# A change to a kernel

A Trainium2 kernel in raw Bass. Each change is traced through the code before it is run; then its result is given, and at the end why.

## The inputs

From the reference program:

~~~python
D_MODEL = 1024
BATCH = 1
SEQ = 256
DEPTH = 2
RMS_EPS = 1e-6
Q_BLOCK = 128
MLA_HEADS = 4
MLA_NOPE = 64
MLA_ROPE = 32
MLA_V = 64
MLA_Q_LORA = 256
MLA_KV_LORA = 128
MLA_WIDTH = MLA_HEADS * MLA_V
ROPE_THETA = 10000.0
GDN_HEADS = 4
GDN_DK = 128
GDN_DV = 128
GDN_CONV = 4
GDN_CHUNK = 64
GDN_WIDTH = GDN_HEADS * GDN_DV
MOBA_HEADS = 4
MOBA_DH = 64
MOBA_BLOCK = 256
MOBA_TOPK = 3
MOBA_WIDTH = MOBA_HEADS * MOBA_DH
T5_BUCKETS = 32
T5_MAX_DIST = 2048
MIX_WIDTH = MLA_WIDTH + GDN_WIDTH + MOBA_WIDTH
IN_SIZES = (
    MLA_Q_LORA, MLA_KV_LORA, MLA_ROPE, MLA_WIDTH,
    GDN_HEADS * GDN_DK, GDN_HEADS * GDN_DK, GDN_WIDTH, GDN_WIDTH,
    GDN_HEADS, GDN_HEADS,
    MOBA_WIDTH, MOBA_WIDTH, MOBA_WIDTH, MOBA_WIDTH,
)
IN_COLS = sum(IN_SIZES)
DEPTH_2 = 4
N_MIXERS = 3
PLE_DIM = 256
D_FF = 2816
EPS = 1e-6
HG_HEADS = 8
HG_DK = D_MODEL // HG_HEADS
HG_DV = D_MODEL // HG_HEADS
HG_CHUNK = 64
ML_HEADS = 4
ML_DQK = D_MODEL // 2 // ML_HEADS
ML_DV = D_MODEL // ML_HEADS
def setup_inputs(seed=0):
    out = dict(first_inputs(seed))
    for name, value in second_inputs(seed + 1).items():
        if name != "x":
            out[name + "_2"] = value
    return out
def setup_inputs(seed=0):
    import zlib
    import numpy as np
    out = dict(_drawn_inputs(seed))
    spreads = {}
    factors = {'norm_w': 3.719,
     'mla_q_norm': 8.0,
     'mla_kv_norm': 8.0,
     'gdn_norm_w': 6.54,
     'hg_lower_bounds_2': 2.766,
     'hg_g_norm_2': 4.325,
     'ml_norm_2': 7.71,
     'sw_q_norm_2': 8.0,
     'sw_k_norm_2': 8.0,
     'sw_sinks_2': 178.112}
    for name, (base, spread) in spreads.items():
        noise = np.random.default_rng([zlib.crc32(name.encode()), seed]).standard_normal(out[name].shape)
        drawn = base * np.exp(spread * noise) if base else spread * noise
        out[name] = __import__('jax').numpy.asarray(drawn.astype(out[name].dtype))
    for name, factor in factors.items():
        out[name] = (out[name] * factor).astype(out[name].dtype)
    return out
~~~

## The kernel

This version passes the check below. Parts that the changes do not touch are left out, as marked.

~~~python
import numpy as np
from contextlib import ExitStack
import concourse.bass as bass
from concourse import mybir
F32 = mybir.dt.float32
F32R = mybir.dt.float32r
ALU = mybir.AluOpType
ACT = mybir.ActivationFunctionType
AX = mybir.AxisListType
P = 128
S = 256
TT = S // P
D = 1024
KD = D // P
# ... lines 15 to 17 left out
NS = 6
# ... lines 19 to 22 left out
AHEAD = NS - 1
EPS = 1e-6
ARENA = 15500
class Signal:
    def __init__(self, k, name):
        self.sem = k.ctx.enter_context(k.nc.semaphore(name))
        self.n = 0
    def up(self):
        self.n += 1
        return self.sem, 1
# ... lines 33 to 35 left out
    def made(self, back=0):
        return self.sem, max(self.n - back, 0)
    def at(self, value):
        return self.sem, value
class Kernel:
    def __init__(self, nc, ctx, n_chunks):
        self.nc, self.ctx = nc, ctx
        self.n_chunks = n_chunks
        self.used = 0
        self.signals = {}
    def sb(self, name, shape, dt=F32):
        return self.ctx.enter_context(self.nc.sbuf_tensor(name, shape, dt))
# ... lines 48 to 56 left out
    def hi(self, act, c, i=0):
        if c >= self.n_chunks:
            return
        s, r = c % NS, c % NR
        act.wait_ge(self.w_loaded[r].sem, 16 * (c // NR + 1) + i * 16 * (TURN // NR))
        if c >= NS:
            act.wait_ge(self.chunk_done.sem, c - NS + 1 + i * TURN)
        act.activation(self.w_hi[:, s, :], self.w_raw[:, r, :], ACT.Copy).then_inc(self.w_hi_ready.sem, 1)
# ... lines 65 to 109 left out
class Arena:
    def __init__(self, buf, size):
        self.buf, self.size = buf, size
        self.clear()
    def clear(self):
        self.at, self.parts = 0, {}
    def __call__(self, name, width):
        if name not in self.parts:
            assert self.at + width <= self.size, (name, self.at + width)
            self.parts[name] = self.buf[:, self.at:self.at + width]
# ... lines 120 to 127 stand in the diff
        k.norms += 1
        self.n = k.norms
        b = 1 - k.cur
        self.b, self.hi, self.lo, self.free = b, k.xh[b], k.xl[b], k.read_until[b]
        self.h0, self.l0 = k("xn_hi_ready").n, k("xn_lo_ready").n
    def split_hi(self, act, m, at):
        if m == 0 and self.free:
            act.wait_ge(*self.k.chunk_done.at(self.free))
        act.wait_ge(*at)
        act.activation(self.hi[:, m, :], self.k.x[:, m, :], ACT.Copy, scale=self.gain[:, m:m + 1])\
           .then_inc(*self.k("xn_hi_ready").up())
    def split_lo(self, dve, m):
        dve.wait_ge(*self.k("xn_hi_ready").at(self.h0 + m + 1))
        dve.scalar_tensor_tensor(out=self.lo[:, m, :], in0=self.k.x[:, m, :], scalar=self.gain[:, m:m + 1],
                                 in1=self.hi[:, m, :], op0=ALU.mult, op1=ALU.subtract)\
# ... lines 143 to 149 stand in the diff
        dve.tensor_tensor(xn[:, 0:4, :], xn[:, 0:4, :], xn[:, 4:8, :], ALU.add).then_inc(*k("square_step").up())
        dve.wait_ge(*k("square_step").made())
        dve.tensor_tensor(xn[:, 0:2, :], xn[:, 0:2, :], xn[:, 2:4, :], ALU.add).then_inc(*k("square_step").up())
# ... lines 153 to 159 stand in the diff
def fold_six(k, dve, n, a, squares, folded):
    step = k("square_step")
    if n == 0:
        dve.wait_ge(*squares)
        dve.tensor_tensor(a[:, 0:2, :], a[:, 0:2, :], a[:, 2:4, :], ALU.add).then_inc(*step.up())
    elif n == 1:
        dve.wait_ge(*squares)
        dve.wait_ge(*step.made())
        dve.tensor_tensor(a[:, 0:2, :], a[:, 0:2, :], a[:, 4:6, :], ALU.add).then_inc(*step.up())
    else:
        dve.wait_ge(*step.made())
# ... lines 171 to 177 stand in the diff
    half = lambda a, j: a[:, 4 * j:4 * j + 4, :]
    @block.scalar
    def _(act):
# ... lines 181 to 187 stand in the diff
    def _(dve):
        if ahead:
            k.lo(dve, late[1][0])
        if adds is not None:
# ... lines 192 to 200 left out
class Inner:
    def __init__(self, k, gain, outer):
        self.k, self.gain = k, gain
        self.squares = k.arena.buf[:, 0:KD * S].rearrange("p (m t) -> p m t", m=KD)
        self.rows = k.arena.buf[:, KD * S:(KD + 1) * S]
        @k.block.vector
        def _(dve):
            dve.tensor_tensor(k.both_gains[:, :], gain, outer, ALU.mult).then_inc(*k("both_gains_ready").up())
# ... lines 209 to 211 left out
    def fold_step(self, dve, n):
        fold_six(self.k, dve, n, self.squares, self.k("inner_square_made").at((4, 6, 6)[n]), "inner_folded")
# ... lines 214 to 222 left out
    def root(self, pool):
        k, step = self.k, self.k("inner_step")
        pool.tensor_tensor(k.inner_col[:, :], k.mean_sq[:, :], k.powers[:, 0:TT], ALU.pow).then_inc(*step.up())
        for a, b, op in ((k.inner_col, k.inner_col, ALU.mult), (k.outer_col, k.inner_sq, ALU.mult),
                         (k.outer_col, k.eps, ALU.add), (k.outer_col, k.powers[:, 0:TT], ALU.pow)):
            pool.wait_ge(*step.made())
            pool.tensor_tensor(k.outer_col[:, :], a[:, :], b[:, :], op).then_inc(*step.up())
        pool.wait_ge(*step.made())
# ... lines 231 to 237 stand in the diff
        mm.then_inc(*k("inner_rows").up())
    def to_x(self, dve):
        k = self.k
        dve.wait_ge(*k("inner_rows").at(1))
        dve.tensor_copy(self.rows, k.ps_sum[:, 0:S]).then_inc(*k("inner_ready").up())
        dve.wait_ge(*k("inner_ready").made())
# ... lines 244 to 254 stand in the diff
            mm = pe.matmul(k.ps_sum[:, tt:tt + 1], k.xn[:, m, tt * P:(tt + 1) * P], k.ones[:, 0:1],
                           start=(m == 0 and tt == 0), stop=(m == tiles[-1]), skip_group_check=True)
# ... lines 257 to 297 stand in the diff
    def tiles(eng, tile, last=None):
        for t in range(3):
            tile(t, 0)
# ... lines 301 to 310 left out
    def _(pe):
# ... lines 312 to 321 left out
        def first():
# ... lines 323 to 338 left out
            for j in range(KD - 2):
                low(j)
# ... lines 341 to 347 stand in the diff
            if t == 1:
                pe.wait_ge(*free[1])
            if t >= 2:
                pe.wait_ge(*hr.at(b0 + t - 1 + STEP * i))
            for n, c in enumerate((at_g(t), at_g(t) + 1)):
                k.wait_chunk(pe, c, i)
                for j in range(KD):
# ... lines 355 to 362 stand in the diff
            down(t - 1, at_g(t) + 2, i)
        tiles(pe, tile, lambda: down(FT - 1, c0 + 3 * FT - 1, 0))
    @block.scalar
    def _(act):
        def tile(t, i):
# ... lines 368 to 376 stand in the diff
            act.activation(k.s[:, t % 2, :], k.ps_gu[t % 2][:, 0:S], ACT.Silu).then_inc(silu.sem, 1)
            if 1 <= t < FT - 1:
                k.hi(act, g + 2 + AHEAD, i)
            act.wait_ge(*hr.at(b0 + t + 1 + STEP * i))
            act.activation(k.h_hi[:, t % 2, :], k.h[:, t % 2, :], ACT.Copy).then_inc(hh.sem, 1)
            if t == FT - 1:
                k.hi(act, g + 2 + AHEAD)
        tiles(act, tile)
    @block.vector
    def _(dve):
# ... lines 387 to 395 stand in the diff
            dve.tensor_tensor(gu, gu, k.rstd[:, :].unsqueeze(1).to_broadcast([P, 2, S]), ALU.mult).then_inc(sc.sem, 1)
            dve.wait_ge(*silu.at(b0 + t + 1 + STEP * i))
# ... lines 398 to 401 left out
            if 1 <= t < FT - 1:
                k.lo(dve, g + 2 + AHEAD, i)
            dve.wait_ge(*hh.at(b0 + t + 1 + STEP * i))
            dve.tensor_tensor(k.h_lo[:, t % 2, :], k.h[:, t % 2, :], k.h_hi[:, t % 2, :], ALU.subtract)\
               .then_inc(hl.sem, 1)
# ... lines 407 to 413 stand in the diff
    k("acc_bank_done").n += KD // 2 - 1
    k.used += 3 * FT
    k.late = ([k.used - 1 + AHEAD], [k.used - 2 + AHEAD, k.used - 1 + AHEAD])
    k.gu_read, k.slot = [hr.made()] * 2, 0
    residual(k, 0.5)
def residual(k, scale):
    xr = k("x_ready")
    before = xr.made()
    def add(dve, j):
# ... lines 423 to 428 left out
        dve.scalar_tensor_tensor(out=k.x[:, 2 * j:2 * j + 2, :], in0=k.ps_acc[:, j, :].rearrange("p (m t) -> p m t", m=2),
                                 scalar=scale, in1=k.x[:, 2 * j:2 * j + 2, :],
                                 op0=ALU.mult, op1=ALU.add).then_inc(xr.sem, 1)
# ... lines 432 to 436 left out
def split_p(k, layer):
    ph, pl = k("p_hi_ready"), k("p_lo_ready")
    @k.block.gpsimd
    def _(pool):
# ... lines 441 to 443 left out
        pool.tensor_copy(k.h_hi[:, 2:4, :], k.p_all[:, layer, :, :]).then_inc(*ph.up())
        pool.wait_ge(*ph.made())
        pool.tensor_tensor(k.h_lo[:, 2:4, :], k.p_all[:, layer, :, :], k.h_hi[:, 2:4, :], ALU.subtract).then_inc(*pl.up())
def ple(k, layer, next_gain):
# ... lines 448 to 455 left out
    free = k.gu_read
    gc = lambda m: c0 + 2 + m
# ... lines 458 to 465 stand in the diff
    def _(pe):
        pe.wait_ge(*pl.made())
# ... lines 468 to 478 left out
            pe.wait_ge(*free[m])
        for j in range(KD):
# ... lines 481 to 494 stand in the diff
            for j in range(KD):
                mm = k.products(pe, out(m), gc(m) % NS, j * P, P,
                                xn_hi[:, j, :], xn_lo[:, j, :], j == 0, j == KD - 1)
# ... lines 498 to 507 stand in the diff
            act.wait_ge(*scaled.at(z0 + m + 1))
            if m >= 2:
                act.wait_ge(*prod.at(r0 + m - 1))
            act.activation(k.s[:, m % 2, :], out(m), ACT.Sigmoid).then_inc(*gate.up())
            if m and nxt:
                nxt.split_hi(act, m - 1, after[m - 1])
                nxt.square(act, m - 1, after[m - 1])
# ... lines 515 to 526 stand in the diff
            dve.tensor_tensor(out(m), out(m), k.rstd[:, :], ALU.mult).then_inc(*scaled.up())
            if m < KD - 1:
                k.lo(dve, c0 + 3 + m + AHEAD)
            if m and nxt:
                nxt.split_lo(dve, m - 1)
            if nxt and m in (5, 7):
                nxt.fold_step(dve, m // 2 - 2)
            dve.wait_ge(*gate.at(g0 + m + 1))
            if m >= 2:
                dve.wait_ge(*after[m - 2])
            dve.tensor_tensor(k.h[:, m % 2, :], k.s[:, m % 2, :], proj(m), ALU.mult).then_inc(*prod.up())
            dve.wait_ge(*prod.at(r0 + m + 1))
# ... lines 539 to 545 stand in the diff
    k.gu_read, k.slot = [gate.at(g0 + KD - 1 + n) for n in range(2)], 0
    if nxt:
        nxt.made()
# ... lines 549 to 553 left out
def setup(nc, ctx, io, n_chunks, n_vec, n_const=1):
# ... lines 555 to 567 left out
    k.xn = k.sb("xn", [P, KD, S])
    k.cur, k.read_until, k.p_read = 1, [0, 0], 0
    k.rstd = k.sb("rstd", [P, S])
    k.rcol = k.sb("rstd_columns", [P, TT])
    k.mean_sq = k.sb("mean_square_columns", [P, TT])
    k.powers = k.sb("powers", [P, 2 * TT])
    k.latent_col = k.sb("latent_columns", [P, 2 * TT])
    k.eps = k.sb("eps", [P, TT])
# ... lines 576 to 582 stand in the diff
    k.ones = k.sb("ones", [P, P])
    k.p_all = k.sb("p_all", [P, 4, 2, S])
    k.t5b = k.p_all[:, :, :, :].rearrange("p a b t -> p (a b) t").rearrange("p (q h) t -> p q h t", q=2)
# ... lines 586 to 599 left out
    k.ps_sum = ctx.enter_context(nc.psum_tensor("ps_sum", [P, 2 * S], F32))
# ... lines 601 to 607 left out
def start(k, io):
# ... lines 609 to 611 left out
    def _(sp):
        k.load(sp, 0)
        sp.dma_start(k.vec[:, :], io["vec"]).then_inc(*k("gains_loaded").up_dma())
        for h in range(2):
            half = slice(h * KD // 2, (h + 1) * KD // 2)
            sp.dma_start(k.x[:, half, :], io["x"][:, half, :]).then_inc(*k(f"x_loaded{h}").up_dma())
# ... lines 618 to 629 left out
    def _(pool):
# ... lines 631 to 634 left out
        pool.memset(k.ones[:, :], 1.0).then_inc(*k("ones_ready").up())
    k.x_at = [k(f"x_loaded{m // 4}").made() for m in range(KD)]
def first_norm(k, gain):
    block = k.block
    t = Norm(k, gain, squares=2)
    at, squares = k.x_at, k("square_made")
    @block.scalar
    def _(act):
        act.wait_ge(*k("gains_loaded").made())
        act.wait_ge(*k("ones_ready").made())
        k.hi(act, 0)
        for m in range(4):
            t.split_hi(act, m, at[m])
        k.hi(act, 1)
        for m in range(4, KD):
            t.split_hi(act, m, at[m])
# ... lines 651 to 657 stand in the diff
    def _(dve):
        k.lo(dve, 0)
        for m in range(3):
# ... lines 661 to 672 left out
CONSTS = {}
# ... lines 674 to 678 left out
    at = sum(p.shape[1] for p in _parts)
# ... lines 680 to 718 left out
def con(k, name, a=0, b=None):
    lo, hi = CONSTS[name]
# ... lines 721 to 723 left out
def project(k, tiles, kt=KD, first=False, scaled=True, with_rstd=False, side=False, again=False, beside=None, before=None, banks=None, later=False, hi_done=False, within=None, alone=0):
    block, made, up = tools(k)
# ... lines 726 to 739 left out
    def reads(engine, eng, split):
        for t, (who, rows, width, work) in enumerate(tiles):
# ... lines 742 to 745 left out
            if t == 0 and with_rstd:
# ... lines 747 to 750 left out
                else:
                    take_rstd(k, eng)
                    eng.wait_ge(*k("rstd_ready").at(k.norms))
# ... lines 754 to 767 left out
            elif engine == "dve" and scaled:
                assert not rows
                eng.tensor_tensor(ps[:, 0:S], ps[:, 0:S], k.rstd[:, :], ALU.mult).then_inc(*sc.up())
# ... lines 771 to 878 left out
def project_rows(k, dst, cols, wide):
    block, made, up = tools(k)
# ... lines 881 to 905 left out
    def _(dve):
# ... lines 907 to 909 left out
        for tt in range(TT):
# ... lines 911 to 913 left out
    if not wide:
        k.gu_taken(b, made("product_read_dve"))
# ... lines 916 to 923 stand in the diff
        self.split_lo(pair)
    def split_hi(self, pair):
        k = self.k
        if not self.at:
            self.b = b = 1 - k.cur
            self.hi, self.lo, self.free = k.xh[b], k.xl[b], k.read_until[b]
        hi, tiles = self.hi, slice(2 * pair, 2 * pair + 2)
        y_at, first = k.y_at[pair], not self.at
        @k.block.scalar
        def _(act):
# ... lines 934 to 936 left out
            act.activation(hi[:, tiles, :], k.xn[:, tiles, :], ACT.Copy).then_inc(*k("xn_hi_ready").up())
        self.at[pair] = k("xn_hi_ready").made(), None
    def split_lo(self, pair):
        k, hi, lo = self.k, self.hi, self.lo
        tiles, hi_at = slice(2 * pair, 2 * pair + 2), self.at[pair][0]
# ... lines 942 to 946 left out
        self.at[pair] = hi_at, k("xn_lo_ready").made()
# ... lines 948 to 959 left out
    def units(self, pe, n):
        k = self.k
        now, self.left = self.left[:n], self.left[n:]
        for t, j in now:
# ... lines 964 to 966 left out
            k.products(pe, self.bank(t), (self.c0 + t) % NS, j * P, P, self.hi[:, j, :], self.lo[:, j, :], first, False)
    def finish(self, pairs):
# ... lines 969 to 971 left out
        k.cur, k.xn_hi, k.xn_lo = self.b, self.hi, self.lo
        pr = k("product_read_dve")
# ... lines 974 to 980 stand in the diff
            for pair in pairs:
                pe.wait_ge(*self.at[pair][0])
                for j in (2 * pair, 2 * pair + 1):
                    for t in range(4):
                        k.with_hi(pe, self.bank(t), (c0 + t) % NS, j * P, P, hi[:, j, :], self.begin(pe, t))
# ... lines 986 to 1014 left out
        def fold(dve, n):
            nxt.fold_step(dve, n)
            if inner:
                inner.fold_step(dve, n)
        @k.block.vector
        def _(dve):
            k.lo_for(dve, c0)
            for t in range(KD):
                dve.wait_ge(*k.chunk_done.at(c0 + t + 1))
                dve.tensor_tensor(k.x[:, t, :], k.x[:, t, :], self.bank(t), ALU.add).then_inc(pr.sem, 1)
                if t:
                    nxt.split_lo(dve, t - 1)
                if 0 < t < KD - 2:
                    k.lo_for(dve, c0 + t)
                if t == 5:
                    fold(dve, 0)
# ... lines 1031 to 1037 stand in the diff
        nxt.made()
        k.inner = inner
        return at[4:]
class Attention:
    def __init__(self, k, n, q, kk, v, scale, bias, gate, y0, slopes=None, sink=None):
        self.k, self.q, self.kk, self.v, self.scale, self.bias = k, q, kk, v, scale, bias
        self.gate, self.y0, self.slopes, self.sink = gate, y0, slopes, sink
        A, H = k.arena, 4
        heads = lambda name, w: A(name, H * w).rearrange("p (h t) -> p h t", h=H)
        self.logit = [heads(f"logit{n % 2}_{tq}", P * (tq + 1)) for tq in range(2)]
        self.pt0, self.pt1 = heads("pt0", S), heads("pt1", P)
        small = A(f"att_columns{n % 2}", 6 * H)
        self.col = lambda what, tq: small[:, (2 * what + tq) * H:(2 * what + tq + 1) * H]
        self.ps = k.ps_acc[:, :, :].rearrange("p (q j) (h t) -> p q (j h) t", q=2, h=2)
        self.scores_at, self.exp_at = [None] * 2, [None] * 2
    def scores(self):
        block, made, up = tools(self.k)
# ... lines 1055 to 1067 left out
    def weights(self):
        block, made, up = tools(self.k)
        for tq in range(2):
# ... lines 1071 to 1074 left out
            def _(dve):
                dve.wait_ge(*self.scores_at[tq])
                dve.wait_ge(*made("transposed"))
                if self.slopes is None:
                    dve.scalar_tensor_tensor(out=L, in0=ps[:, tq, :, 0:K], scalar=self.scale, in1=self.bias(tq),
                                             op0=ALU.mult, op1=ALU.add).then_inc(*up("logits_ready"))
# ... lines 1081 to 1104 left out
    def values(self, fill=((), (), ())):
        k = self.k
        block, made, up = tools(k)
        H = 4
        pt0, pt1 = self.pt0, self.pt1
        for tq in range(2):
# ... lines 1111 to 1113 left out
            def _(dve):
                dve.wait_ge(*self.exp_at[tq])
                if self.sink is not None:
                    dve.tensor_tensor(total, total, es, ALU.add).then_inc(*up("row_sum_ready"))
# ... lines 1118 to 1125 left out
            def _(pe):
                if tq == 0:
                    k.gu_free(pe, 0)
                    k.gu_free(pe, 1)
                    pe.wait_ge(*made("misc_free"))
# ... lines 1131 to 1153 left out
        def _(eng):
# ... lines 1155 to 1158 left out
            else:
                eng.tensor_copy(pt1, misc).then_inc(*up("misc_free"))
# ... lines 1161 to 1186 left out
    block, made, up = tools(k)
# ... lines 1188 to 1219 left out
def first_layer(k, v, out, meanwhile=None, between=None):
    if meanwhile is not None:
        first_norm(k, v[:, 0:8])
    block, made, up = tools(k)
    H, TAPS, G = 4, 4, 8
    buf, ident = k.arena.buf, con(k, "ident")
    at = lambda a, n, w=S: buf[:, a:a + n * w].rearrange("p (m t) -> p m t", m=n)
# ... lines 1227 to 1243 left out
    latent_gain, conv_w, gain, a_log, dt_bias = v[:, 8:11], v[:, 11:59], v[:, 59:60], v[:, 60:64], v[:, 64:68]
# ... lines 1245 to 1267 left out
    def run(*named, later=False, hi_done=False):
# ... lines 1269 to 1280 left out
        def beside(eng, engine, i, read):
# ... lines 1282 to 1285 left out
            if engine == "act":
                eng.wait_ge(*read)
                eng.activation(qkv[:, t, :], raw[:, b, 0:S], ACT.Copy, scale=w(0)).then_inc(tap.sem, 1)
                return
            eng.wait_ge(*tap.at(n))
            for j in range(1, TAPS):
                if j > 1:
                    eng.wait_ge(*cd.made())
                eng.scalar_tensor_tensor(out=qkv[:, t, :], in0=raw[:, b, j:j + S], scalar=w(j), in1=qkv[:, t, :],
                                         op0=ALU.mult, op1=ALU.add).then_inc(*cd.up())
            conv_at[t] = tap_end[b] = cd.made()
        c = k.used
        at = project(k, plain, beside=beside, before=before, banks=[bank(b) for b, _ in named], later=later,
                     hi_done=hi_done)
# ... lines 1300 to 1310 left out
    def conv_silu(first, end):
        last = max((conv_at[t] for t in range(first, end)), key=lambda w: w[1])
        @block.scalar
        def _(act):
            act.wait_ge(*last)
            act.activation(flat(qkv[:, first:end, :]), flat(qkv[:, first:end, :]), ACT.Silu).then_inc(*up("conv_silu_ready"))
# ... lines 1317 to 1336 left out
    def _(act):
        k.hi_for(act, c0)
        act.wait_ge(*made("product_read_dve"))
        act.activation(sq, cq, ACT.Square).then_inc(*up("square_ready"))
        act.preload_act_table_set("natural_log_exp_and_others")
    @block.vector
    def _(dve):
# ... lines 1344 to 1346 left out
        dve.tensor_tensor(misc, k.ps_acc[:, 0, 0:S], k.rstd[:, :], ALU.mult).then_inc(*up("acc_read"))
    run(("g0", 4))
    @block.tensor
    def _(pe):
        pe.wait_ge(*made("square_ready"))
        pe.wait_ge(*made("misc_free"))
# ... lines 1353 to 1367 left out
    def _(dve):
# ... lines 1369 to 1373 left out
        dve.tensor_copy(ba, k.ps_acc[:, 1, 0:S].rearrange("p (t c) -> p t c", t=TT)[:, :, 0:8]).then_inc(*up("acc_read"))
# ... lines 1375 to 1402 left out
    def _(act):
        act.wait_ge(*gate_args)
        act.activation(low, low, ACT.Exp).then_inc(*up("gate_exp"))
# ... lines 1406 to 1408 left out
        act.activation(low, low, ACT.Ln, bias=1.0).then_inc(*up("gate_exp"))
# ... lines 1410 to 1435 left out
    def _(dve):
# ... lines 1437 to 1439 left out
        dve.scalar_tensor_tensor(out=g, in0=aa, scalar=0.0, in1=low, op0=ALU.max, op1=ALU.add).then_inc(*gate_step.up())
        dve.tensor_scalar(beta, beta, 1.0, None, ALU.add).then_inc(*gate_step.up())
# ... lines 1442 to 1490 left out
    def _(dve):
# ... lines 1492 to 1498 left out
        dve.tensor_tensor(qh[64:96, :, :], qh[64:96, :, :], t1[64:96, :, :], ALU.add).then_inc(*up("att_operands"))
# ... lines 1500 to 1521 left out
    def silu_gate(dst, at):
        @block.scalar
        def _(act):
            act.wait_ge(*at)
            act.activation(dst, dst, ACT.Silu).then_inc(*up("gate_ready"))
# ... lines 1527 to 1544 left out
    def _(act):
        act.wait_ge(*made("conv_silu_ready"))
        act.wait_ge(*scored)
        act.activation(sq_k, flat(qkv[:, 4:8, :]), ACT.Square).then_inc(*up("square_ready"))
# ... lines 1549 to 1558 left out
    def _(act):
        act.wait_ge(*made("conv_silu_ready"))
        act.activation(sq_q, flat(qkv[:, 0:4, :]), ACT.Square).then_inc(*up("square_ready"))
# ... lines 1562 to 1565 left out
    for n, (squares, root, a) in enumerate(halves):
# ... lines 1567 to 1577 left out
    def _(act):
        act.wait_ge(*made("y_ready"))
        act.wait_ge(*made("t5_stored"))
        for n, (squares, root, a) in enumerate(halves):
# ... lines 1582 to 1584 left out
        for n, (squares, root, a) in enumerate(halves):
            act.wait_ge(*k("acc_read").made(1 - n))
            act.activation(root, root, ACT.Exp, scale=-0.5).then_inc(*up("rs_step"))
# ... lines 1588 to 1609 left out
    def _(dve):
        dve.wait_ge(*made("gate_columns_ready"))
        dve.tensor_copy(gc, ps_gc[:, 0:G])
        dve.tensor_scalar(ngc, ps_gc[:, 0:G], -1.0, None, ALU.mult).then_inc(*up("misc_free"))
        dve.wait_ge(*made("misc_free"))
# ... lines 1615 to 1619 left out
    def _(act):
# ... lines 1621 to 1623 left out
        act.activation(acc_flat, grow[:, 4 * P:8 * P], ACT.Exp).then_inc(*up("acc_read"))
# ... lines 1625 to 1653 left out
    half = lambda t, g: four(t)[:, 4 * g:4 * g + 4, :]
# ... lines 1655 to 1694 left out
    def _(act):
        act.wait_ge(*z_at)
        act.activation(flat(z), flat(z), ACT.Silu).then_inc(*up("gate_ready"))
# ... lines 1698 to 1719 left out
    def _(dve):
# ... lines 1721 to 1726 left out
        for g in range(2):
            dve.tensor_tensor(half(U, g), eye, half(Lm[0], g), ALU.subtract).then_inc(*ur[g].up())
# ... lines 1729 to 1962 left out
    block, made, _ = tools(k)
# ... lines 1964 to 2011 left out
    at = np.cumsum([0, 256, 128, 32, 256, 512, 512, 512, 512, 4, 4, 256, 256, 256, 256])
# ... lines 2013 to 2025 left out
def columns(v):
# ... lines 2027 to 2034 left out
    block, made, up = tools(k)
# ... lines 2036 to 2066 left out
class Levels:
    def __init__(self, k, g, plain, q, kk, f, f2, at0, at1, rotation):
        self.k, self.rotation = k, rotation
        part = lambda t: t[:, g * CH:(g + 1) * CH]
        self.plain, self.q, self.kk = part(plain), part(q), part(kk)
        self.heads = slice(4 * g, 4 * g + 4)
        self.at0, self.at1 = at0, at1
        self.totals, at = [part(f)], g * CH
        for lv in range(1, LEVELS):
            w = CH >> lv
            self.totals.append(f2[:, at:at + w])
            at += w
        self.f = part(f)
        self.q_at = self.k_at = self.copied = None
        self.operands = [None] * LEVELS
        self.product = {}
# ... lines 2083 to 2092 left out
        up, made = self.k("q_decayed").up, self.k("q_decayed").made
# ... lines 2094 to 2177 left out
        z, zn, at = self.operands[lv]
# ... lines 2179 to 2182 left out
        _, ps, at = self.product[lv]
# ... lines 2184 to 2197 left out
        _, ps, at = self.product["across"]
# ... lines 2199 to 2217 left out
        _, ps, at = self.product["turned"]
# ... lines 2219 to 2229 left out
def hgrn(k, g_norm, lb, out):
    block, made, up = tools(k)
    A = k.arena
# ... lines 2233 to 2276 left out
    def value_rows(c):
        half, j0 = c // 4, c % 4 * 2
# ... lines 2279 to 2478 left out
    block, made, up = tools(k)
# ... lines 2480 to 2490 left out
def mlstm(k, b_if, norm_g, out):
    block, made, up = tools(k)
    A = k.arena
# ... lines 2494 to 2498 left out
    squares = A("squares", KD * S)
# ... lines 2500 to 2510 left out
    step, exp, turned = k("mlstm_gate_step"), k("mlstm_gate_exp"), k("mlstm_gates_turned")
# ... lines 2512 to 2525 left out
    def gate_steps(eng, engine, t, read):
        if engine == "dve":
            if t == 1:
                eng.wait_ge(*turned.at(1))
                eng.tensor_tensor(gates[:, 0:2, :], k.ps_misc[:, 0:S].rearrange("p (t c) -> p t c", t=TT)[:, :, 0:8],
                                  b_if.unsqueeze(1).to_broadcast([P, 2, 8]), ALU.add).then_inc(step.sem, 1)
            if t == 2:
# ... lines 2533 to 2535 left out
                eng.tensor_scalar(view(low), gates[:, 0:2, 4:8], -CAP, None, ALU.mult).then_inc(step.sem, 1)
            if t == 3:
                eng.wait_ge(*step.at(2))
                eng.tensor_scalar(neg, fg, 0.0, None, ALU.min)
                eng.tensor_tensor(low, fg, low, ALU.min).then_inc(step.sem, 1)
        else:
            if t == 3:
                eng.wait_ge(*step.at(1))
                eng.activation(raw, raw, ACT.Tanh, scale=1.0 / CAP).then_inc(exp.sem, 1)
                eng.preload_act_table_set("natural_log_exp_and_others")
            if t == 4:
                eng.wait_ge(*step.at(3))
                eng.activation(low, low, ACT.Exp).then_inc(exp.sem, 1)
                eng.wait_ge(*exp.at(2))
                eng.activation(low, low, ACT.Ln, bias=1.0).then_inc(exp.sem, 1)
    project(k, [("mul", False, P, m(den, 0))] + [("mul", False, P, m(q, h)) for h in range(H)],
            first=True, with_rstd=True, beside=gate_steps, within=turn_gates)
    step.n, exp.n = 3, 3
# ... lines 2554 to 2565 left out
    def _(dve):
        dve.wait_ge(*made("gate_columns_ready"))
        dve.tensor_copy(fc, k.ps_misc[:, 0:8])
        dve.tensor_tensor(rc, k.ps_misc[:, 0:8], ig, ALU.add).then_inc(*up("misc_free"))
    project(k, [("mul", False, P, m(kt, 2))])
    @block.tensor
    def _(pe):
        pe.wait_ge(*made("misc_free"))
# ... lines 2574 to 2609 left out
    def exponentials(act):
        act.wait_ge(*made("decay_args"))
        act.activation(w0, w0, ACT.Exp, scale=-1.0)
        act.activation(w1, w1, ACT.Exp, scale=-1.0)
        act.activation(em, em, ACT.Exp).then_inc(*up("decay_exp"))
        act.preload_act_table(ACT.Sigmoid)
    def value_rows(c, then=None):
        half, j0 = c // 4, c % 4 * 2
# ... lines 2618 to 2623 left out
        def _(pe):
            k.wait_chunk(pe, c0)
            if c == 0:
                pe.wait_ge(*made("misc_free"))
# ... lines 2628 to 2695 left out
        for half in range(2):
# ... lines 2697 to 2703 left out
    def _(act):
# ... lines 2705 to 2708 left out
        for half in range(2):
            act.wait_ge(*k("heads_ready").made(1 - half))
            act.activation(squares[:, half * CH:(half + 1) * CH], k.ps_acc[:, 2 * half:2 * half + 2, :].rearrange("p j c -> p (j c)"),
                           ACT.Square).then_inc(*up("square_ready"))
    @block.vector
    def _(dve):
# ... lines 2715 to 2717 left out
        dve.scalar_tensor_tensor(out=den, in0=den, scalar=EPS, in1=den, op0=ALU.mult, op1=ALU.mult).then_inc(*up("den_step"))
# ... lines 2719 to 2721 left out
    def sums(half):
        @block.tensor
        def _(pe):
            pe.wait_ge(*squares_at[half])
# ... lines 2726 to 2731 left out
    def roots(half):
        d = bank_of(den, half)
        @block.vector
        def _(dve):
            dve.wait_ge(*sum_at_half[half])
# ... lines 2737 to 2740 left out
        def _(act):
            act.wait_ge(*made("head_sums_read"))
            act.activation(d, d, ACT.Ln).then_inc(*up("rs_step"))
            act.wait_ge(*made("rs_step"))
            act.activation(d, d, ACT.Exp, scale=-0.5).then_inc(*up("rs_step"))
# ... lines 2746 to 2765 left out
    def last_sigmoid(pair, at):
        @block.scalar
        def _(act):
            for w in at:
                act.wait_ge(*w)
            act.activation(bank_of(gate, pair), bank_of(gate, pair), ACT.Sigmoid).then_inc(*up("gate_ready"))
# ... lines 2772 to 2812 left out
class Window:
    def __init__(self, k, g, q, kz, v, slopes, sink):
        self.k, self.g, self.q, self.kz, self.v, self.slopes, self.sink = k, g, q, kz, v, slopes, sink
        A = k.arena
        heads = lambda name, w: A(name, 4 * w).rearrange("p (h t) -> p h t", h=4)
        self.logit = [heads(f"logit{g % 2}_{tq}", P * (tq + 1)) for tq in range(2)]
        self.pt0, self.pt1 = heads("pt0", S), heads("pt1", P)
        small = A(f"att_columns{g % 2}", 24)
        self.col = lambda what, tq: small[:, (2 * what + tq) * 4:(2 * what + tq + 1) * 4]
        self.key = lambda h: 2 * (g // 2) + h % 2
        squares = lambda ps: ps.rearrange("p (h t) -> p h t", h=4)
        self.score = [squares(k.ps_acc[:, 0, :]), squares(k.ps_acc[:, 1:3, :].rearrange("p j c -> p (j c)"))]
        self.side = [squares(k.ps_acc[:, 3, :]), squares(k.ps_sum[:, :]), squares(k.ps_misc[:, :])]
        self.scores_at, self.max_at, self.exp_at, self.turn_at = ([None] * 2 for _ in range(4))
        self.turned = [None] * 3
# ... lines 2828 to 2841 left out
    def weights(self, tq, turned):
# ... lines 2843 to 2845 left out
        rm, bias = k("row_max_ready"), con(k, "distance", P if tq == 0 else 0)
# ... lines 2847 to 2875 left out
    def normal(self, tq):
# ... lines 2877 to 2880 left out
        def _(dve):
            dve.wait_ge(*self.exp_at[tq])
            dve.tensor_tensor(total, total, es, ALU.add).then_inc(*rs.up())
# ... lines 2884 to 2935 left out
def swa(k, gains, sinks, out):
    block, made, up = tools(k)
    A = k.arena
# ... lines 2939 to 2956 left out
    def squares(m):
        @block.scalar
        def _(act):
            act.wait_ge(*read[m])
            act.wait_ge(*read[m + 1])
            act.activation(sq[:, m:m + 2, :], q[:, m:m + 2, :], ACT.Square).then_inc(*up("square_ready"))
# ... lines 2963 to 2974 left out
    def logs(m):
        ps, at = sum_at[m]
        scale, bias = (1.0, small) if m == 8 else (1.0 / 64, k.eps[:, 0:1])
        @block.scalar
        def _(act):
# ... lines 2980 to 2982 left out
            act.activation(flat(rs, m), ps, ACT.Ln, scale=scale, bias=bias).then_inc(*up("rs_step"))
        root_at[m] = made("rs_step")
    def roots(m):
        @block.scalar
        def _(act):
            act.wait_ge(*root_at[m])
            act.activation(flat(rs, m), flat(rs, m), ACT.Exp, scale=-0.5).then_inc(*up("rs_step"))
# ... lines 2990 to 3156 left out
    at = out.finish((3,))
# ... lines 3158 to 3191 left out
def build(nc, io, out, n_chunks):
    with ExitStack() as ctx:
# ... lines 3194 to 3196 left out
        at = [0]
# ... lines 3198 to 3203 left out
        gain = lambda layer, n: gains[layer][:, n * KD:(n + 1) * KD]
        bounds, hg_norm, ml, sw = vec(4 * KD), vec(2), vec(8 + KD), vec(18)
        first_layer(k, firsts[0], OutProjection(k, firsts[1][:, 0:8]), lambda: t5_bias(k, io), lambda: lower_bounds(k, bounds))
        inner = Inner(k, final, gain(0, 0))
        first_layer(k, firsts[1], OutProjection(k, k.both_gains, inner))
        load_p(k, io)
        load_masks(k, io)
        for layer in range(4):
# ... lines 3212 to 3218 stand in the diff
            elif layer == 1:
                mlstm(k, ml[:, 0:8], ml[:, 8:8 + KD], o_proj)
            else:
                swa(k, sw[:, 0:2], sw[:, 2:18], o_proj)
            split_p(k, layer)
# ... lines 3224 to 3277 left out
~~~

## The check

Each version is built for the chip and then run in the instruction-level simulator with its race detector on. The run must end, and the outputs must be finite and agree with the reference within bounds. A version can fail by a data race, a semaphore race, a deadlock, NaN or inf, wrong values, a read of memory that it has not written, or a refusal by the build. The simulator fills memory that was never written with NaN and refuses most reads of bytes that still belong to an earlier tile.

## Change 1, to the kernel above

~~~diff
--- before.py
+++ after.py
@@ -120,8 +120,10 @@
             self.at += width
         return self.parts[name]
 class Norm:
-    def __init__(self, k, gain, squares=KD):
-        self.k, self.gain = k, gain
+    def __init__(self, k, gain, squares=KD, columns=True):
+        self.k, self.gain, self.columns = k, gain, columns
+        k.columns += columns
+        k.newest = self
         k("square_made").n += squares
         self.squares = k("square_made").n
         self.tiles = (0,) if squares < KD else (0, 6, 7)
@@ -143,7 +145,8 @@
            .then_inc(*self.k("xn_lo_ready").up())
     def square(self, act, m, at):
         act.wait_ge(*at)
-        act.activation(self.k.xn[:, m, :], self.k.x[:, m, :], ACT.Square).then_inc(self.k("square_made").sem, 1)
+        act.activation(self.k.xn[:, m, :], self.k.x[:, m, :], ACT.Square, scale=D ** -0.5)\
+           .then_inc(self.k("square_made").sem, 1)
     def fold(self, dve):
         k, xn = self.k, self.k.xn
         dve.wait_ge(*k("square_made").at(self.squares))
@@ -153,7 +156,16 @@
         dve.wait_ge(*k("square_step").made())
         dve.tensor_tensor(xn[:, 0, :], xn[:, 0, :], xn[:, 1, :], ALU.add).then_inc(*k("squares_folded").up())
     def fold_step(self, dve, n):
-        fold_six(self.k, dve, n, self.k.xn, self.k("square_made").at(self.squares - KD + (4, 6, 6)[n]), "squares_folded")
+        k, xn, step = self.k, self.k.xn, self.k("square_step")
+        if n < 2 or self.columns:
+            fold_six(k, dve, n, xn, k("square_made").at(self.squares - KD + (4, 6, 6)[n]), "squares_folded")
+        elif n == 2:
+            dve.wait_ge(*k("square_made").at(self.squares))
+            dve.wait_ge(*step.made())
+            dve.tensor_tensor(xn[:, 0:2, :], xn[:, 0:2, :], xn[:, 6:8, :], ALU.add).then_inc(*step.up())
+        else:
+            dve.wait_ge(*step.made())
+            dve.tensor_tensor(xn[:, 0, :], xn[:, 0, :], xn[:, 1, :], ALU.add).then_inc(*k("squares_folded").up())
     def made(self):
         self.k.take(self.b, self.h0, self.l0, 1)
         self.k.summed = self.tiles, self.k("square_made").at(self.squares)
@@ -171,7 +183,7 @@
         dve.tensor_tensor(a[:, 0, :], a[:, 0, :], a[:, 1, :], ALU.add).then_inc(*k(folded).up())
 def norm(k, gain, ahead=False):
     block = k.block
-    t = Norm(k, gain, squares=2)
+    t = Norm(k, gain, squares=2, columns=not ahead)
     adds, at, late = k.adds, k.x_at, k.late
     xn, x = k.xn, k.x
     squares = k("square_made")
@@ -181,7 +193,7 @@
         for m in range(KD):
             t.split_hi(act, m, at[m])
         for j in range(2):
-            act.activation(half(xn, j), half(x, j), ACT.Square).then_inc(squares.sem, 1)
+            act.activation(half(xn, j), half(x, j), ACT.Square, scale=D ** -0.5).then_inc(squares.sem, 1)
         for c in late[0]:
             k.hi(act, c)
     @block.vector
@@ -231,7 +243,7 @@
         return pool.tensor_tensor(k.rcol[:, :], k.outer_col[:, :], k.inner_col[:, :], ALU.mult)
     def turned(self, pe):
         k = self.k
-        pe.wait_ge(*k("rstd_col").at(k.norms))
+        pe.wait_ge(*k("rstd_col").at(k.columns))
         pe.wait_ge(*k("rstd_ready").at(k.norms))
         for tt in range(TT):
             mm = pe.transpose(k.ps_sum[:, tt * P:(tt + 1) * P], k.inner_col[:, tt:tt + 1].to_broadcast([P, P]), k.ident)
@@ -244,11 +256,10 @@
         for m in range(KD):
             dve.scalar_tensor_tensor(out=k.x[:, m, :], in0=k.x[:, m, :], scalar=self.gain[:, m:m + 1], in1=self.rows,
                                      op0=ALU.mult, op1=ALU.mult).then_inc(*k("x_ready").up())
-def sum_squares(k, pe, n=None, summed=None):
-    n = n or k.norms
+def sum_squares(k, pe):
     pe.wait_ge(*k("misc_free").made())
-    tiles, squares = k.summed if summed is None else summed
-    pe.wait_ge(*k("squares_folded").at(n))
+    tiles, squares = k.summed
+    pe.wait_ge(*k("squares_folded").at(k.norms))
     pe.wait_ge(*squares)
     for m in tiles:
         for tt in range(TT):
@@ -257,41 +268,47 @@
     if k.inner:
         mm = k.inner.sum(pe)
     mm.then_inc(k("sum_sq_col").sem, 1)
-def root_in(k, act, n=None):
-    n = n or k.norms
-    act.wait_ge(*k("sum_sq_col").at(n))
+def root_in(k, act):
+    act.wait_ge(*k("sum_sq_col").at(k.columns))
     if k.inner:
         act.activation(k.inner_sq[:, :], k.ps_sum[:, TT:2 * TT], ACT.Copy, scale=1.0 / D)
-    act.activation(k.mean_sq[:, :], k.ps_sum[:, 0:TT], ACT.Identity, scale=1.0 / D, bias=k.eps[:, 0:1])\
+    act.activation(k.mean_sq[:, :], k.ps_sum[:, 0:TT], ACT.Identity, bias=k.eps[:, 0:1])\
        .then_inc(k("mean_sq_col").sem, 1)
-def spread_root(k, n=None):
-    n = n or k.norms
+def spread_root(k):
     @k.block.gpsimd
     def _(pool):
-        pool.wait_ge(k("mean_sq_col").sem, n)
+        pool.wait_ge(k("mean_sq_col").sem, k.columns)
         if k.inner:
             ins = k.inner.root(pool)
         else:
             ins = pool.tensor_tensor(k.rcol[:, :], k.mean_sq[:, :], k.powers[:, 0:TT], ALU.pow)
         ins.then_inc(k("rstd_col").sem, 1)
-def rstd_rows(k, pe, n=None):
-    n = n or k.norms
-    pe.wait_ge(*k("rstd_col").at(n))
-    if n == 1:
+def rstd_rows(k, pe):
+    pe.wait_ge(*k("rstd_col").at(k.columns))
+    if k.norms == 1:
         pe.wait_ge(*k("constants_loaded").made())
     for tt in range(TT):
         mm = pe.transpose(k.ps_sum[:, tt * P:(tt + 1) * P], k.rcol[:, tt:tt + 1].to_broadcast([P, P]), k.ident)
     mm.then_inc(k("rstd_rows").sem, 1)
-def take_rstd(k, dve, n=None):
-    n = n or k.norms
-    dve.wait_ge(*k("rstd_rows").at(n))
+def take_rstd(k, dve):
+    dve.wait_ge(*k("rstd_rows").at(k.columns))
     dve.tensor_copy(k.rstd[:, :], k.ps_sum[:, 0:S]).then_inc(k("rstd_ready").sem, 1)
+def sum_everywhere(k, pe, n):
+    pe.wait_ge(*k("misc_free").made())
+    pe.wait_ge(*k("squares_folded").at(n))
+    pe.matmul(k.ps_sum[:, 0:S], k.ones[:, :], k.xn[:, 0, :], start=True, stop=True).then_inc(*k("mean_sq_rows").up())
+def root_everywhere(k, act, at):
+    act.wait_ge(*at)
+    act.activation(k.rstd[:, :], k.ps_sum[:, 0:S], ACT.Ln, bias=k.eps[:, 0:1]).then_inc(*k("root_log").up())
+    act.wait_ge(*k("root_log").made())
+    act.activation(k.rstd[:, :], k.rstd[:, :], ACT.Exp, scale=-0.5).then_inc(k("rstd_ready").sem, 1)
 def ffn(k):
     block = k.block
     c0 = k.used
     silu, hr, hh, hl, sc = k("silu_ready"), k("h_ready"), k("h_hi_ready"), k("h_lo_ready"), k("gu_scaled")
     b0 = silu.n
     free, hi_at, lo_at = k.gu_read, k.xn_hi_at, k.xn_lo_at
+    newest, inner = k.newest, k.inner
     LOOPS = (FT - 6) // STEP
     def at_g(t):
         return c0 if t == 0 else c0 + 3 * t - 1
@@ -341,7 +358,8 @@
             high(KD - 1)
             low(KD - 2)
             low(KD - 1)
-            sum_squares(k, pe)
+            if inner:
+                sum_squares(k, pe)
         def tile(t, i):
             if t == 0:
                 return first()
@@ -355,8 +373,10 @@
                     mm = k.products(pe, k.ps_gu[t % 2][:, n * S:(n + 1) * S], c % NS, j * P, P,
                                     k.xn_hi[:, j, :], k.xn_lo[:, j, :], False, j == KD - 1,
                                     start=(n == 0 and j == 0))
-                    if t == 1 and n == 0 and j == (KD - 1 if k.inner else 4):
+                    if t == 1 and n == 0 and j == KD - 1 and inner:
                         rstd_rows(k, pe)
+                    if t == 1 and n == 0 and j == 4 and not inner:
+                        sum_everywhere(k, pe, k.norms)
                 mm.then_inc(k.chunk_done.sem, 1)
                 if t == 2 and n == 0 and k.inner:
                     k.inner.turned(pe)
@@ -368,9 +388,15 @@
             g = at_g(t)
             k.hi(act, g + AHEAD, i)
             if t == 0:
+                if inner:
+                    act.preload_act_table(ACT.Silu)
+                    root_in(k, act)
+                else:
+                    act.preload_act_table_set("natural_log_exp_and_others")
+            k.hi(act, g + 1 + AHEAD, i)
+            if t == 0 and not inner:
+                root_everywhere(k, act, k("mean_sq_rows").made())
                 act.preload_act_table(ACT.Silu)
-                root_in(k, act)
-            k.hi(act, g + 1 + AHEAD, i)
             act.wait_ge(*sc.at(b0 + t + 1 + STEP * i))
             if t >= 2:
                 act.wait_ge(*hr.at(b0 + t - 1 + STEP * i))
@@ -387,9 +413,14 @@
         def tile(t, i):
             g = at_g(t)
             k.lo(dve, g + AHEAD, i)
+            if t == 0 and not inner:
+                newest.fold_step(dve, 2)
             k.lo(dve, g + 1 + AHEAD, i)
             if t == 0:
-                take_rstd(k, dve)
+                if inner:
+                    take_rstd(k, dve)
+                else:
+                    newest.fold_step(dve, 3)
                 dve.wait_ge(*k("rstd_ready").at(k.norms))
             dve.wait_ge(k.chunk_done.sem, g + 2 + i * TURN)
             gu = k.ps_gu[t % 2][:, :].rearrange("p (n t) -> p n t", n=2)
@@ -407,7 +438,8 @@
             if t == 2 and k.inner:
                 k.inner.to_x(dve)
         tiles(dve, tile)
-    spread_root(k)
+    if inner:
+        spread_root(k)
     k.inner = None
     for s in (silu, hr, hh, hl, sc):
         s.n += FT
@@ -458,8 +490,8 @@
     p_hi, p_lo = k.h_hi[:, 2:4, :], k.h_lo[:, 2:4, :]
     out = lambda m: (k.ps_gu[0], k.ps_gu[1], k.ps_misc)[m % 3][:, 0:S]
     proj = lambda m: k.ps_acc[:, m // 2, (m % 2) * S:(m % 2 + 1) * S]
-    n, summed = k.norms, k.summed
-    nxt = None if next_gain is None else Norm(k, next_gain)
+    n = k.norms
+    nxt = None if next_gain is None else Norm(k, next_gain, columns=False)
     xr.n += KD
     after = [xr.at(x0 + m + 1) for m in range(KD)]
     @block.tensor
@@ -481,14 +513,13 @@
             pe.wait_ge(*hi_at[j])
             for m in range(2):
                 k.with_hi(pe, out(m), gc(m) % NS, j * P, P, xn_hi[:, j, :], j == 0)
-        sum_squares(k, pe, n, summed)
         for j in range(KD):
             pe.wait_ge(*lo_at[j])
             for m in range(2):
                 mm = k.with_lo(pe, out(m), gc(m) % NS, j * P, P, xn_lo[:, j, :], j == KD - 1)
                 if j == KD - 1:
                     mm.then_inc(k.chunk_done.sem, 1)
-        rstd_rows(k, pe, n)
+        sum_everywhere(k, pe, n)
         for m in range(2, KD):
             k.wait_chunk(pe, gc(m))
             pe.wait_ge(*(gate.at(g0 + m - 2) if m > 2 else k("misc_free").made()))
@@ -498,10 +529,11 @@
             mm.then_inc(k.chunk_done.sem, 1)
     @block.scalar
     def _(act):
-        act.preload_act_table(ACT.Sigmoid)
+        act.preload_act_table_set("natural_log_exp_and_others")
         for j in range(3):
             k.hi(act, c0 + j + AHEAD)
-        root_in(k, act, n)
+        root_everywhere(k, act, k("mean_sq_rows").made())
+        act.preload_act_table(ACT.Sigmoid)
         for m in range(KD):
             if m < KD - 1:
                 k.hi(act, c0 + 3 + m + AHEAD)
@@ -515,12 +547,10 @@
         if nxt:
             nxt.split_hi(act, KD - 1, after[KD - 1])
             nxt.square(act, KD - 1, after[KD - 1])
-    spread_root(k, n)
     @block.vector
     def _(dve):
         for j in range(3):
             k.lo(dve, c0 + j + AHEAD)
-        take_rstd(k, dve, n)
         dve.wait_ge(*k("rstd_ready").at(n))
         for m in range(KD):
             dve.wait_ge(*k.chunk_done.at(gc(m) + 1))
@@ -539,7 +569,6 @@
             dve.tensor_tensor(k.x[:, m, :], k.x[:, m, :], k.h[:, m % 2, :], ALU.add).then_inc(xr.sem, 1)
         if nxt:
             nxt.split_lo(dve, KD - 1)
-            nxt.fold_step(dve, 2)
     k.x_at = after
     k.used += 2 + KD
     k.p_read = c0 + 2
@@ -576,7 +605,7 @@
     k.inner_sq, k.inner_col, k.outer_col = (k.sb(n, [P, TT]) for n in ("inner_square_columns", "inner_columns", "outer_columns"))
     k.both_gains = k.sb("both_gains", [P, KD])
     k.inner = None
-    k.norms = 0
+    k.norms = k.columns = 0
     k.s = k.sb("silu", [P, 2, S])
     k.h = k.sb("h", [P, 2, S])
     k.vec = k.sb("vec", [P, n_vec])
@@ -651,7 +680,7 @@
         k.hi(act, 2)
         for j in range(2):
             half = slice(4 * j, 4 * j + 4)
-            act.activation(k.xn[:, half, :], k.x[:, half, :], ACT.Square).then_inc(squares.sem, 1)
+            act.activation(k.xn[:, half, :], k.x[:, half, :], ACT.Square, scale=D ** -0.5).then_inc(squares.sem, 1)
         for c in range(3, AHEAD):
             k.hi(act, c)
     @block.vector
@@ -916,8 +945,8 @@
         k.slot = 1 - b
     k.used += n
 class OutProjection:
-    def __init__(self, k, next_gain, inner=None):
-        self.k, self.next_gain, self.inner = k, next_gain, inner
+    def __init__(self, k, next_gain, inner=None, columns=True):
+        self.k, self.next_gain, self.inner, self.columns = k, next_gain, inner, columns
         self.at, self.begun, self.banks, self.left, self.c0 = {}, set(), None, [], None
     def split(self, pair):
         self.split_hi(pair)
@@ -974,7 +1003,7 @@
         x0 = pr.n
         at = [pr.at(x0 + m + 1) for m in range(KD)]
         pr.n += KD
-        nxt, inner = Norm(k, self.next_gain), self.inner
+        nxt, inner = Norm(k, self.next_gain, columns=self.columns), self.inner
         hi, lo = self.hi, self.lo
         @k.block.tensor
         def _(pe):
@@ -1031,7 +1060,8 @@
             k.lo_for(dve, c0 + KD - 2)
             fold(dve, 1)
             nxt.split_lo(dve, KD - 1)
-            fold(dve, 2)
+            if nxt.columns:
+                fold(dve, 2)
             k.lo_for(dve, c0 + KD - 1)
         k.used += KD
         k.x_at = at
@@ -3212,7 +3242,7 @@
             ffn(k)
             norm(k, gain(layer, 1))
             k.arena.clear()
-            o_proj = OutProjection(k, gain(layer, 2))
+            o_proj = OutProjection(k, gain(layer, 2), columns=False)
             if layer % 3 == 0:
                 j = layer // 3
                 hgrn(k, hg_norm[:, j:j + 1], k.lb if layer else None, o_proj)
~~~

### Trace

**1. Hunks in order.**
- `Norm` gains `columns`, bumps `k.columns`, sets `k.newest`.
- `Square` takes `scale=D ** -0.5` in `square`, `norm` and `first_norm` (xn).
- `fold_step` gets a four-step form for non-column norms.
- `norm` sets `columns=not ahead`.
- The column helpers count with `k.columns`, and `root_in` drops 1/D on the outer mean.
- New `sum_everywhere` (PE, ps_sum, `mean_sq_rows`) and `root_everywhere` (ACT, rstd, `root_log`, `rstd_ready`).
- `ffn` and `ple` use these, except when `inner` is set in `ffn`.
- `setup` starts `k.columns` at zero. `OutProjection` passes the flag, defers fold 2, and the layer loop sets `columns=False`.

**2. Is the mean right?**
D=1024, so the scale is 1/32 and each square is x²/1024, an exact power-of-two change. Column path: `mm = pe.matmul(k.ps_sum[:, tt:tt + 1], ... k.ones[:, 0:1]` sums to the mean directly, and `root_in` adds eps with scale 1. `inner_sq` keeps `scale=1.0 / D`; its squares live in `self.squares` in the arena, not in xn. The lines that make them are left out and untouched by the diff. New path: ones[128,128].T @ xn[:,0,:] puts the partition sum on every row. Ln(mean+eps), then Exp(-0.5·) gives rstd.

**3. Does xn[:,0] hold all eight tiles?**
Non-column steps: step 0 adds 2:4 into 0:2, step 1 adds 4:6, step 2 adds 6:8, step 3 adds tile 1 to tile 0. All eight are covered. For `norm(ahead=True)`, `fold` halves 8→4→2→1, also complete. For the column form of `fold_step`, `fold_six` ends after six tiles and `self.tiles` is (0,6,7). Each set sums to eight tiles.

**4. Who runs steps 2 and 3, and are they run once?**
`ple` runs 0 and 1 through `m in (5, 7)` and `m // 2 - 2`. The final `fold_step(dve, 2)` is removed. `finish` runs 0 and 1 and skips 2 when `columns` is false. The next `ffn` runs 2 and 3 at t=0 on `newest`. Each norm therefore raises `squares_folded` once, matching `.at(n)`. Step 2 waits `square_made` at `self.squares`, which covers tiles 6 and 7. Could `ffn` meet a column norm without `inner`? The first ffn follows `OutProjection(k, k.both_gains, inner)`, so `inner` is set. Printed later producers are `o_proj` with False and `ple`'s `nxt` with False. The calls after `split_p` are left out. Nothing printed gives ffn a `squares=2` norm.

**5. Counters.**
`sum_sq_col`, `mean_sq_col`, `rstd_col` and `rstd_rows` rise only on column norms and are waited at `k.columns`. `rstd_ready` rises once per norm, by `take_rstd` or by the Exp, and is waited at the norm number. In `ple`, `nxt` is built before the blocks, but `n = k.norms` is taken first and passed to `sum_everywhere`. `k.columns` is not read in `ple`. `mean_sq_rows` uses `up()` in the PE block, traced before ACT evaluates `made()`, so ACT waits for the new value. Only t==1 of the three peeled tiles issues it.

**6. Deadlock in ffn at t=0?**
ACT issues hi(c0+5) and hi(c0+6), then waits `mean_sq_rows`. hi(c0+6) needs chunk_done c0+1, from `first()`. PE reaches t=1: it waits `free[1]` (earlier work), then chunk c0+2, which was split before this ffn. It does j=0..4, then waits `squares_folded`. DVE does lo(c0+5), step 2, lo(c0+6), step 3. lo(c0+6) needs hi(c0+6), issued by ACT before its wait. PE then raises `mean_sq_rows`, ACT raises `rstd_ready`, and DVE scales. If Ln had stood before hi(c0+6), DVE and PE would have been stuck; it stands after. Steady tiles are unchanged.

**7. Deadlock in ple?**
PE completes chunks c0 to c0+3 without rstd, then runs `sum_everywhere`. ACT before its wait needs at most chunk_done c0+2 for hi(c0+7). DVE's three lo calls follow those hi calls. The ahead norm's fold was issued on DVE earlier. Only then does m=2 start. `out(2)` is ps_misc and keeps its own `misc_free` wait. No cycle.

**8. xn hazards.**
In `ple`, `nxt.square(0)` overwrites the tile that PE reads. ACT waited `mean_sq_rows`, raised on that matmul's completion. In ffn the deferred DVE folds write xn; the next ACT squares follow the same semaphore, which follows `squares_folded`. Between `finish` and ffn, the printed `split_p` touches h_hi, h_lo and p_all only. The removed PE `wait_ge(*squares)` is replaced by DVE's wait in step 2 and the fold count. Closed by `pe.wait_ge(*k("squares_folded").at(n))`.

**9. rstd now written by ACT.**
Previously DVE wrote it after its own reads. In ple, the earlier readers are the ffn scalings raising `sc`, which ACT waited tile by tile. In ffn after ple, the readers raised `scaled`, and ACT waited for each. In ffn after a mixer, its scalings are on DVE ahead of steps 2 and 3 in a FIFO queue; the chain then goes `squares_folded`, PE, `mean_sq_rows`, ACT. Some readers of `rstd` are left out. A later `take_rstd` overwrite is by DVE, which waited `rstd_ready`. Ln to Exp in place is separated by the `root_log` wait. Since DVE and ACT increments of `rstd_ready` belong to successive norms chained through those same waits, neither can stand in for the other.

**10. ps_sum, one bank.**
`[P, 512]` fp32 is 2 KiB. The new matmul has `start=True`, 256 columns, and clears only its own bank; the open gate/up groups are in ps_gu. Is ACT's Ln read finished before the next PE write? After ple, PE waited `gate.at(...)`, raised by ACT after Ln and Exp. After ffn, PE waited `h_ready`, which follows `silu`, which follows Ln. After a mixer, PE's `squares_folded` wait precedes the write; it follows `square_made`, which ACT raises after Ln.

**11. Legality and numbers.**
Both operands are fp32 SBUF and the output is fp32 PSUM. ACT reads PSUM, which is allowed, with a [P,1] bias already used by `logs`. eps and ones predate this use. The Trainium skill's page on ScalarE activation LUTs says `natural_log_exp_and_others` holds both Ln and Exp and that copy is in every set, so one set serves the section. The same page measures Exp at up to 165 ULP, about 1e-5 relative; that is small, and swa uses the same form. No tensor is added, only two semaphores; the total cannot be formed.

**12. Weighing.**
No printed line fails. The riskiest access is ACT's in-place write of `k.rstd` after DVE readers of the previous norm, closed by `act.wait_ge(*at)` on `mean_sq_rows`, which follows the DVE fold. Next is the order of hi(c0+6) before the wait, which holds. Residual risk lies in left-out callers of the changed helpers and in left-out rstd readers. The forecast is a pass.

Verdict before the run: it passes the check (chance of passing: 85 in 100).

### Result

The version passed the check. It also gave the right result on a Trainium2 chip.

## Why change 1 passed

A near version produced NaN or inf:

~~~text
NonfiniteError: h has 16048 nonfinite elements, 48.974609375%
~~~

From that version to this one:

~~~diff
--- before.py
+++ after.py
@@ -298,7 +298,9 @@
     pe.wait_ge(*k("squares_folded").at(n))
     pe.matmul(k.ps_sum[:, 0:S], k.ones[:, :], k.xn[:, 0, :], start=True, stop=True).then_inc(*k("mean_sq_rows").up())
-def root_everywhere(k, dve, at):
-    dve.wait_ge(*at)
-    dve.tensor_scalar(k.rstd[:, :], k.ps_sum[:, 0:S], EPS, -0.5, ALU.add, ALU.mult).then_inc(k("rstd_ready").sem, 1)
+def root_everywhere(k, act, at):
+    act.wait_ge(*at)
+    act.activation(k.rstd[:, :], k.ps_sum[:, 0:S], ACT.Ln, bias=k.eps[:, 0:1]).then_inc(*k("root_log").up())
+    act.wait_ge(*k("root_log").made())
+    act.activation(k.rstd[:, :], k.rstd[:, :], ACT.Exp, scale=-0.5).then_inc(k("rstd_ready").sem, 1)
 def ffn(k):
     block = k.block
@@ -387,8 +389,13 @@
             k.hi(act, g + AHEAD, i)
             if t == 0:
+                if inner:
+                    act.preload_act_table(ACT.Silu)
+                    root_in(k, act)
+                else:
+                    act.preload_act_table_set("natural_log_exp_and_others")
+            k.hi(act, g + 1 + AHEAD, i)
+            if t == 0 and not inner:
+                root_everywhere(k, act, k("mean_sq_rows").made())
                 act.preload_act_table(ACT.Silu)
-                if inner:
-                    root_in(k, act)
-            k.hi(act, g + 1 + AHEAD, i)
             act.wait_ge(*sc.at(b0 + t + 1 + STEP * i))
             if t >= 2:
@@ -415,5 +422,4 @@
                 else:
                     newest.fold_step(dve, 3)
-                    root_everywhere(k, dve, k("mean_sq_rows").made())
                 dve.wait_ge(*k("rstd_ready").at(k.norms))
             dve.wait_ge(k.chunk_done.sem, g + 2 + i * TURN)
@@ -524,7 +530,9 @@
     @block.scalar
     def _(act):
-        act.preload_act_table(ACT.Sigmoid)
+        act.preload_act_table_set("natural_log_exp_and_others")
         for j in range(3):
             k.hi(act, c0 + j + AHEAD)
+        root_everywhere(k, act, k("mean_sq_rows").made())
+        act.preload_act_table(ACT.Sigmoid)
         for m in range(KD):
             if m < KD - 1:
@@ -544,5 +552,4 @@
         for j in range(3):
             k.lo(dve, c0 + j + AHEAD)
-        root_everywhere(k, dve, k("mean_sq_rows").made())
         dve.wait_ge(*k("rstd_ready").at(n))
         for m in range(KD):
~~~

The place where it could most easily have broken is the arithmetic that turns the mean square into `rstd`. It must be (mean + eps) to the power −0.5. The passing code gets it in two activations: `ACT.Ln, bias=k.eps[:, 0:1]` on `k.ps_sum[:, 0:S]`, then, after `act.wait_ge(*k("root_log").made())`, `ACT.Exp, scale=-0.5`. In Exp, −0.5 multiplies a logarithm, so it becomes an exponent.

The near version wrote `EPS, -0.5, ALU.add, ALU.mult`. That gives −0.5·(mean + eps): a negative number that grows with the mean where the root shrinks. Every `ffn` without `inner` and every `ple` is then scaled wrongly, and the residual stream feeds the growth back. The run reports `h has 16048 nonfinite elements`. That the values overflow first is likely; the message names no instruction.

The deciding rule is the code's own arithmetic, with one skill-page fact: ACTIVATE computes func(scale·in + bias).

Moving the work to ACT adds an ordering need. `k.hi(act, g + 1 + AHEAD, i)` stands before `root_everywhere`. DVE's `k.lo` of that chunk precedes `newest.fold_step(dve, 3)`, which the PE sum awaits, so the opposite order would close a cycle (not run).

The trace in hindsight. The forecast was right. Step 2 decided it: scaled squares, ones matmul, Ln with eps, Exp with −0.5 give the root. Step 6 recounts correctly: `hi(c0+6)` needs `chunk_done` c0+1, which `first()` supplies, and it is issued before the wait. Step 7 also holds: `hi(c0+7)` needs c0+2, and PE finishes four chunks before `sum_everywhere`. Steps 4 and 9 rested on left-out lines: the calls after `split_p` and some `rstd` readers. The pass settles both for the checker, and the correct chip result shows no harm there in that run. The accuracy doubt in step 11 is settled within the check's bounds.

To carry over. When a reciprocal root moves to another engine or form, write out the formula each operator pair computes: −0.5 is an exponent under pow or after Ln, but only a factor under `ALU.mult`. Then check that the new wait stands after every operand split that the awaited chain needs.
